# A change to a kernel

A Trainium2 kernel in raw Bass. Each change is traced through the code before it is run; then its result is given, and at the end why.

## The inputs

From the reference program:

~~~python
D_MODEL = 1024
BATCH = 1
SEQ = 256
DEPTH = 2
N_MIXERS = 2
N_A_LAYERS = (DEPTH + N_MIXERS - 1) // N_MIXERS
N_B_LAYERS = DEPTH // N_MIXERS
HG_HEADS = 8
HG_DK = D_MODEL // HG_HEADS
HG_DV = D_MODEL // HG_HEADS
HG_CHUNK = 128
LRU_WIDTH = D_MODEL
LRU_BLOCKS = 4
LRU_BW = LRU_WIDTH // LRU_BLOCKS
CONV_W = 4
CONV_LEFT = 2
LRU_C = 8.0
PEER_HEADS = 8
PEER_NKEYS = 128
PEER_NEXPERTS = PEER_NKEYS * PEER_NKEYS
PEER_DQ = 256
PEER_TOPK = 16
PEER_BLOCK = 128
EPS = 1e-6
DEEPNORM_ALPHA = (2 * DEPTH) ** 0.25
DEEPNORM_BETA = (8 * DEPTH) ** -0.25
LN_EPS = 1e-5
RMS_EPS = 1e-6
NUM_BUCKETS = 32
REL_MAX_DIST = 2048
REL_HEADS = 4
GDN_HEADS = 6
GDN_DK = 128
GDN_DV = 128
GDN_CONV = 4
GDN_CHUNK = 64
GDN_QK = GDN_HEADS * GDN_DK
GDN_V = GDN_HEADS * GDN_DV
SWA_CONFIGS = ((128, 1), (512, 4), (2048, 16))
SWA_GROUPS = len(SWA_CONFIGS)
SWA_HEADS = 4
SWA_HEAD_DIM = 64
SWA_BLOCK = 128
SWA_QKV = SWA_GROUPS * SWA_HEADS * SWA_HEAD_DIM
SWA_OUT = SWA_HEADS * SWA_HEAD_DIM
def setup_inputs(seed=0):
    out = dict(first_inputs(seed))
    for name, value in second_inputs(seed + 1).items():
        if name != "x":
            out[name + "_2"] = value
    return out
def setup_inputs(seed=0):
    import zlib
    import numpy as np
    out = dict(_drawn_inputs(seed))
    spreads = {}
    factors = {'norm_g': 2.822,
     'hg_norm_g': 7.714,
     'lru_b_a': 8.0,
     'lru_b_x': 8.0,
     'rel_bias_2': 5.798,
     'gdn_norm_w_2': 5.396,
     'diff_lambda_2': 8.0,
     'diff_norm_w_2': 7.075,
     'gla_b_gate_2': 7.167,
     'gla_norm_w_2': 7.266,
     'ffn_conv_b_2': 6.584}
    for name, (base, spread) in spreads.items():
        noise = np.random.default_rng([zlib.crc32(name.encode()), seed]).standard_normal(out[name].shape)
        drawn = base * np.exp(spread * noise) if base else spread * noise
        out[name] = jnp.asarray(drawn.astype(out[name].dtype))
    for name, factor in factors.items():
        out[name] = (out[name] * factor).astype(out[name].dtype)
    return out
~~~

## The kernel

This version passes the check below. Parts that the changes do not touch are left out, as marked.

~~~python
import math
from contextlib import ExitStack
import numpy as np
# ... lines 4 to 9 stand in the diff
AX = mybir.AxisListType
P = 128
T = 256
# ... lines 13 to 19 stand in the diff
PEER_HEADS = 8
NKEYS = 128
TOPK = 16
EARLY = 52
MAIN = NKEYS - EARLY
# ... lines 25 to 39 left out
DIAGONAL, CROSS = PAIR_LEVELS, PAIR_LEVELS + 1
# ... lines 41 to 56 left out
    at, out = 0, {}
# ... lines 58 to 61 left out
STREAM = [
    ("hg_in", 5 * DC), ("hg_out", DC), ("wq0", 2 * PEER_HEADS), ("keys0", 2),
    ("early0", EARLY), ("experts0", 2 * MAIN), ("late0", EARLY),
    ("lru_in", 2 * DC), ("lru_gates", 8), ("lru_out", DC),
    ("wq1", 2 * PEER_HEADS), ("keys1", 2),
    ("early1", EARLY), ("experts1", 2 * MAIN), ("late1", EARLY),
    ("even_in", 42), ("even_out", DC), ("up0", 2 * FC), ("down0", FC),
# ... lines 69 to 75 stand in the diff
    def up(self, sem, by=1):
        self.count[id(sem)] = self.count.get(id(sem), 0) + by
        return self.count[id(sem)]
# ... lines 79 to 84 left out
def build(nc, tiles, ada_in, x_in, params_in, consts_in, small_in, masks_in, lam_in, bias_in, skew, out):
# ... lines 86 to 89 left out
    with ctx:
        def sb(name, cols, dt=F32):
            return ctx.enter_context(nc.sbuf_tensor(name, [P, cols], dt))
        sems = {}
        def sem(name):
# ... lines 95 to 112 stand in the diff
        PA = ctx.enter_context(nc.psum_tensor("PA", [P, 4 * 512], F32))
        PB = ctx.enter_context(nc.psum_tensor("PB", [P, 4 * 512], F32))
        def p(name, i=0, n=None):
            at, size = pcol[name]
            return par[:, at + i:at + i + (size if n is None else n)]
        def c(name, i=0, n=None):
            at, size = ccol[name]
            return con[:, at + i:at + i + (size if n is None else n)]
        def big(at, n):
            return BIG[:, at:at + n]
        def chunks(ap, t=T):
# ... lines 124 to 129 stand in the diff
        taken = sem("product_taken")
        PRODUCTS = [("hg_in", 5 * DC), ("hg_out", DC), ("wq0", 16), ("lru_in", 16), ("lru_out", DC),
                    ("wq1", 16), ("even_in", 42), ("even_out", DC), ("up0", 2 * FC),
                    ("odd_in", 24), ("odd_out", DC), ("up1", 2 * FC)]
        product_at, _ = columns(PRODUCTS)
# ... lines 135 to 137 left out
        for d in range(2):
            HG.append(dict(chunks=DC, heads=HG_HEADS, v_made=d == 1,
# ... lines 140 to 143 left out
                           vt=big(100 * T, DC * T)))
        ADA_RING, ADA_SUMS = big(40 * T, DC * TILE), big(72 * T, 12 * D)
# ... lines 146 to 185 left out
        def _(sp):
            w = Tally()
            sp.dma_start(par[:, :], params_in).then_inc(sem("params_loaded"), 16)
            sp.dma_start(X[:, :], x_in).then_inc(sem("x_loaded"), 16)
            sp.dma_start(con[:, :], consts_in).then_inc(sem("consts_loaded"), 16)
            sp.dma_start(SM[:, :], small_in).then_inc(sem("small_loaded"), 16)
            def load(s, n):
# ... lines 193 to 202 stand in the diff
        @block.tensor
        def _(pe):
# ... lines 205 to 224 stand in the diff
                q0 = product_at[name][0]
# ... lines 226 to 232 stand in the diff
                    ins.then_inc(tile_done, 1)
                loop(n, body, peel=1 if q0 == 0 else 0)
            def all_taken(name):
                q0, n = product_at[name]
                pe.wait_ge(taken, q0 + n)
# ... lines 238 to 259 left out
            def decay_attention(cfg):
# ... lines 261 to 274 left out
                for lev in range(CROSS + 1):
                    dst = (PB, PA)[lev % 2]
# ... lines 277 to 291 left out
                vt, at_, ax = cfg["vt"], cfg["at"], cfg["ax"]
# ... lines 293 to 303 left out
            def peer(layer):
# ... lines 305 to 307 left out
                r0, n = STREAM_AT[f"keys{layer}"]
                for i in range(n):
# ... lines 310 to 316 left out
                    ins.then_inc(tile_done, 1)
                pe.wait_ge(sem("key_scores"), TT * (layer + 1))
                r0, n = STREAM_AT[f"early{layer}"]
                e0 = layer * EARLY
# ... lines 321 to 327 stand in the diff
                    ins.then_inc(tile_done, 1)
                loop(n, early, peel=1)
# ... lines 330 to 336 left out
                g0 = layer * 64
                def group(r, it):
                    pe.wait_ge(sem("onehots_ready"), it * 4 + (g0 + r + 1))
                    if not isinstance(it, int) or g0 + r >= 4:
                        pe.wait_ge(sem("gates_folded"), it * 4 + (g0 + r - 3))
# ... lines 342 to 345 left out
                    ins.then_inc(sem("gates_psum"), 1)
                for r in range(4):
                    group(r, 0)
                with pe.Fori(1, 16) as it:
                    for r in range(4):
                        group(r, it)
                pe.wait_ge(sem("gates_folded"), g0 + 64)
# ... lines 353 to 393 stand in the diff
                pe.wait_ge(sem("ffn_hidden_ready"), w.up(sem("ffn_hidden_ready")))
                for k in range(n):
                    wt = tile(r0 + k)
                    for m in range(DC):
                        ins = mm(PA[:, m * T:(m + 1) * T], wt[:, m * P:(m + 1) * P],
                                 big(k * T, T), start=k == 0 and m % 2 == 0, stop=k == n - 1,
                                 skip_group_check=True)
                    ins.then_inc(tile_done, 1)
# ... lines 402 to 407 left out
            def even_mixer():
# ... lines 409 to 434 left out
                for h in range(GDN_HEADS):
                    if h >= 2:
                        pe.wait_ge(sem("decay_taken"), w.up(sem("decay_taken")))
                    dst = PB[:, (h % 2) * 512:(h % 2) * 512 + T]
# ... lines 439 to 448 left out
                for i, (a, b) in enumerate((("k", "k"), ("k", "q"))):
                    for j, (s, t) in enumerate(((0, 0), (0, 1), (1, 1))):
                        n = i * 3 + j
                        dst = (PA, PB)[n % 2]
# ... lines 453 to 508 left out
                pe.wait_ge(sem("head_squares"), w.up(sem("head_squares")))
# ... lines 510 to 520 left out
            def attend(keys, kind):
                n = 0
                for h in range(4):
# ... lines 524 to 530 stand in the diff
                            for g in range(SWA_GROUPS):
                                at = (g * 2 + h // 2) * T
                                ins = mm(S_[:, g * T:(g + 1) * T],
                                         e["qb"][lo:lo + SWA_DH, at + t * P:at + (t + 1) * P],
                                         e["kb"][lo:lo + SWA_DH, at:at + T], start=True, stop=True)
                        else:
                            e = ODD
                            for i in range(2):
                                lo = i * 64
# ... lines 540 to 553 stand in the diff
                            for i in range(nk):
                                g, kc = i // TT, i % TT
                                vt = ((g * 2 + h // 2) * TT + kc) * P + lo
                                ins = mm(o, e["vbt"][:, vt:vt + SWA_DH], e["probt"][:, i * P:(i + 1) * P],
                                         start=i == 0, stop=i == nk - 1)
                        else:
                            o = PB[:, (n % 4) * 512:(n % 4) * 512 + P]
# ... lines 561 to 570 stand in the diff
                all_taken("odd_in")
                for k in range(DC):
                    ins = mm(PB[0:GATE_RANK, 0:T],
# ... lines 574 to 584 left out
                pe.wait_ge(sem("head_squares"), w.up(sem("head_squares")))
# ... lines 586 to 594 left out
                pe.wait_ge(sem("head_squares"), w.up(sem("head_squares")))
# ... lines 596 to 611 left out
            pe.wait_ge(sem("head_squares"), w.up(sem("head_squares")))
# ... lines 613 to 625 left out
            r0, n = STREAM_AT["lru_gates"]
# ... lines 627 to 663 left out
        def _(act):
            w = Tally()
            fn = nc.scalar.activation
            def all_taken(name):
                q0, n = product_at[name]
                act.wait_ge(taken, q0 + n)
            def evacuate(name, dst, func=ACT.Identity, first=0, last=None):
                q0, n = product_at[name]
                r0 = STREAM_AT[name][0]
# ... lines 673 to 679 left out
                full = (last - first) // 8
# ... lines 681 to 684 left out
                else:
                    full = 0
# ... lines 687 to 706 left out
            def decay_attention(cfg):
                n = cfg["heads"] * T
                act.wait_ge(sem("decay_vt_psum"), w.up(sem("decay_vt_psum")))
                fn(cfg["vt"], PA[:, 0:n], ACT.Identity).then_inc(sem("decay_vt_ready"), 1)
# ... lines 711 to 717 left out
            def peer(layer):
                evacuate(f"wq{layer}", big(0, 16 * T))
                r0, n = STREAM_AT[f"keys{layer}"]
# ... lines 721 to 726 stand in the diff
                        act.wait_ge(tile_done, it * 8 + (r0 + i + 1))
                        fn(BIG[:, bass.ds(it * (8 * T) + (MAIN + i) * T, T)],
                           PB[:, (i % 4) * 512:(i % 4) * 512 + T],
                           ACT.Gelu_apprx_tanh).then_inc(sem("early_gelu"), 1)
                    full = (last - first) // 8
# ... lines 732 to 742 left out
                fn(slots[:, :].rearrange("p (j t c) -> p t j c", j=3, t=TT),
                   PA[:, 0:6 * P].rearrange("p (t j c) -> p t j c", j=3, t=TT),
                   ACT.Identity).then_inc(sem("slots_ready"), 1)
                g0 = layer * 64
                gates = chunks(BIG[:, :])
                def group(r, it):
                    act.wait_ge(sem("gates_psum"), it * 4 + (g0 + r + 1))
                    fn(gates[:, 0:MAIN, bass.ds(it * 16 + r * 4, 4)],
                       PA[:, r * 512:(r + 1) * 512].rearrange("p (t j) -> p j t", t=4)[:, 0:MAIN, :],
                       ACT.Identity).then_inc(sem("gates_copied"), 1)
                with act.Fori(0, 16) as it:
# ... lines 754 to 768 stand in the diff
                fn(big(0, FC * T), big(0, FC * T), ACT.Silu).then_inc(sem("gate_silu"), 1)
            def attend(kind, e, dst_chunk):
# ... lines 771 to 790 stand in the diff
                            at = (6 + h // 2) * T + t * P
                        else:
                            rows, at = slice(0, P), h * T + t * P
                        ins = fn(e["mix"][rows, at:at + P], PB[rows, (n % 4) * 512:(n % 4) * 512 + P],
                                 ACT.Identity)
# ... lines 796 to 802 stand in the diff
                qkv = big(0, 18 * T)
                act.wait_ge(taken, product_at["even_in"][0] + 42)
# ... lines 805 to 845 left out
                for lev in range(1, PAIR_LEVELS):
# ... lines 847 to 849 left out
                    fn(e["p2"], PB[:, 0:12 * P], ACT.Identity).then_inc(sem("inv_p2_ready"), 1)
                act.wait_ge(sem("delta0_psum"), w.up(sem("delta0_psum")))
                fn(e["d0"], PA[:, 0:6 * P], ACT.Identity).then_inc(sem("delta0_ready"), 1)
                act.wait_ge(sem("delta1_psum"), w.up(sem("delta1_psum")))
                fn(e["d1"], PA[:, 0:6 * P], ACT.Identity).then_inc(sem("delta1_ready"), 1)
                act.wait_ge(sem("gdn_out_psum"), w.up(sem("gdn_out_psum")))
                fn(e["mix"][:, 0:6 * T], PB[:, 0:6 * T], ACT.Identity).then_inc(sem("heads_ready"), 1)
                head_norm(e["mix"][:, 0:6 * T], e["sq"], 6)
                act.wait_ge(sem("swa_vt_psum"), w.up(sem("swa_vt_psum")))
                fn(e["vbt"], PA[:, 0:12 * P], ACT.Identity).then_inc(sem("swa_vt_ready"), 1)
                attend("swa", e, 6)
            def odd_mixer():
# ... lines 862 to 864 left out
                fn(e["gd"][0:GATE_RANK, :], PB[0:GATE_RANK, 0:T], ACT.Identity).then_inc(sem("gd_ready"), 1)
                act.wait_ge(taken, product_at["odd_in"][0] + 24)
# ... lines 867 to 876 left out
                fn(e["vct"], PA[:, 0:8 * P], ACT.Identity).then_inc(sem("diff_vt_ready"), 1)
# ... lines 878 to 884 stand in the diff
            act.wait_ge(sem("params_loaded"), w.up(sem("params_loaded"), 16))
# ... lines 886 to 918 left out
            r0, n = STREAM_AT["lru_gates"]
            for i in range(n):
                d, kind, half = i // 4, (i // 2) % 2, i % 2
# ... lines 922 to 955 left out
        def _(dve):
            w = Tally()
            v = nc.vector
            tt, ts, stt = v.tensor_tensor, v.tensor_scalar, v.scalar_tensor_tensor
# ... lines 960 to 962 left out
            def loop(n, body):
                full = n // 8
                if full >= 2:
                    with dve.Fori(0, full) as it:
                        for i in range(8):
                            body(i, it)
                else:
                    full = 0
                for i in range(8 * full, n):
                    body(i, 0)
# ... lines 973 to 1095 left out
            def decay_attention(cfg):
# ... lines 1097 to 1101 left out
                def diff(lev):
                    size = 2 << lev if lev < DIAGONAL else T
# ... lines 1104 to 1107 left out
                v.memset(cfg["at"], 0.0).then_inc(sem("dve_step"), 1)
# ... lines 1109 to 1148 left out
                    dve.wait_ge(sem("dve_step"), w.up(sem("dve_step")))
            def peer(layer):
# ... lines 1151 to 1156 stand in the diff
                    dve.wait_ge(sem("dve_step"), w.up(sem("dve_step")))
                    s = VAL.rearrange("p (h s a) -> p h s a", s=2, a=TOPK)
# ... lines 1159 to 1164 left out
                    v.tensor_scalar(low, cpos, 15, None, ALU.bitwise_and).then_inc(sem("dve_step"), 1)
                    dve.wait_ge(sem("dve_step"), w.up(sem("dve_step")))
                    v.tensor_copy(HIGH_F, high)
                    v.tensor_copy(LOW_F, low).then_inc(sem("dve_step"), 1)
# ... lines 1169 to 1183 left out
                    tt(gt, cv, wide(cv[:, :, 0:1], P, nh, TOPK), ALU.subtract).then_inc(sem("gate_diff"), 1)
# ... lines 1185 to 1192 left out
                g0 = layer * 64
                def group(r, it):
                    if not isinstance(it, int) or g0 + r >= 2:
                        dve.wait_ge(sem("gates_psum"), it * 4 + (g0 + r - 1))
# ... lines 1197 to 1205 left out
                def fold(g, it):
                    dve.wait_ge(sem("gates_copied"), it * 4 + (g0 + g + 1))
                    dst = gates[:, MAIN:, bass.ds(it * 16 + g * 4, 4)]
# ... lines 1209 to 1211 left out
                dve.wait_ge(sem("early_gelu"), (layer + 1) * EARLY)
# ... lines 1213 to 1216 left out
                with dve.Fori(1, 16) as it:
                    for r in range(4):
                        group(r, it)
# ... lines 1220 to 1234 stand in the diff
                convolve(f"up{i}", 2 * FC, BIG[:, :], lambda tap: wt[tap], [-2, -1, 0], [0] * 3,
                         p("ffn_conv_b", i * 44, 44))
# ... lines 1237 to 1240 left out
                add_sums(f"down{i}")
            def attend(kind, e):
                groups = 3 if kind == "swa" else 2
# ... lines 1244 to 1255 stand in the diff
                            v.reduce_max(stat[:, 0:1], e["prob"], AX.X).then_inc(sem("dve_step"), 1)
                            dve.wait_ge(sem("dve_step"), w.up(sem("dve_step")))
                            n = 1
                        else:
                            tt(pr, pr, over(e["neg"][:, t * T:(t + 1) * T], 2), ALU.add).then_inc(sem("dve_step"), 1)
                            dve.wait_ge(sem("dve_step"), w.up(sem("dve_step")))
# ... lines 1262 to 1281 stand in the diff
                convolve("even_in", 18, BIG[:, :],
                         lambda tap: p("gdn_conv_w", tap * 18, 18), [-3, -2, -1, 0], [0] * 4, None)
# ... lines 1284 to 1331 left out
                for i in range(2):
                    for j in range(3):
# ... lines 1334 to 1337 left out
                        if i == 0:
                            dst = chunks(e["m01"], P) if j == 1 else mt[:, :, 0 if j == 0 else 1, :]
                        else:
                            dst = chunks((e["qk0"], e["qk01"], e["qk1"])[j], P)
# ... lines 1342 to 1362 left out
                tt(y3, over(ident, 12), ct3, ALU.subtract).then_inc(sem("dve_step"), 1)
# ... lines 1364 to 1376 left out
                vt = e["vt"].rearrange("p (h t c) -> p h t c", t=TT, c=P)
                for h in range(GDN_HEADS):
                    ins = stt(e["r1"][:, h * P:(h + 1) * P], PB[:, h * P:(h + 1) * P],
                              e["nbeta"][:, 6 + h:7 + h], vt[:, h, 1, :], ALU.mult, ALU.add)
                ins.then_inc(sem("carry_ready"), 1)
                head_norm(e["mix"][:, 0:6 * T], e["sq"], 6, lambda h: p("gdn_norm_w"), e["z"])\
# ... lines 1383 to 1389 stand in the diff
                dve.wait_ge(sem("gate_psum"), w.up(sem("gate_psum")))
                for i in range(2):
                    ins = ts(e["g1"][:, i * T:(i + 1) * T], PB[:, 512 + i * 512:512 + i * 512 + T],
# ... lines 1393 to 1397 left out
                stt(e["g1"], e["g1"], 0.0, e["g2"], ALU.min, ALU.subtract).then_inc(sem("dve_step"), 1)
                dve.wait_ge(sem("dve_step"), w.up(sem("dve_step")))
                ts(GLA["e"], e["g1"], 1.0 / GLA_TAU, None, ALU.mult)
                ts(GLA["q"], GLA["q"], GLA_DK ** -0.5, None, ALU.mult).then_inc(sem("dve_step"), 1)
# ... lines 1402 to 1413 left out
                v.tensor_reduce(stat[:, 6:8], lv[:, :, 0, :], AX.X, ALU.add).then_inc(sem("lam_sums"), 1)
                dve.wait_ge(sem("lam_exp"), w.up(sem("lam_exp")))
                tt(stat[:, 4:5], stat[:, 9:10], stat[:, 8:9], ALU.subtract).then_inc(sem("dve_step"), 1)
                dve.wait_ge(sem("dve_step"), w.up(sem("dve_step")))
                ts(stat[:, 4:5], stat[:, 4:5], -LAM_INIT, None, ALU.add).then_inc(sem("dve_step"), 1)
# ... lines 1419 to 1539 left out
        def _(pool):
# ... lines 1541 to 1575 left out
def constants():
# ... lines 1577 to 1582 left out
    parts = {
        "ident": eye, "ones": ones, "mean_d": ones / D, "mean_head": ones / P,
        "iota": np.tile(i, (P, 1)), "iota16": np.tile(np.arange(TOPK), (P, 1)),
        "tri": s <= t, "strict": s < t, "pairs": np.concatenate(pairs, 1),
        "eps": np.tile([1e-6, 1e-5], (P, 1)), "zero": np.zeros((P, P)),
# ... lines 1588 to 1604 left out
    low = np.concatenate([m.T for m in pairs], 1)
# ... lines 1606 to 1608 left out
def tiles_of(w):
    k, m = w.shape
    return w.reshape(k // P, P, m // P, P).transpose(2, 1, 0, 3).reshape(m // P, P, -1)
def column_chunks(v):
    return v.reshape(-1, P).T
# ... lines 1614 to 1620 stand in the diff
    for l in range(2):
        put(f"wq{l}", tiles_of(a["peer_w_q"][l]))
        put(f"keys{l}", a["peer_keys"][l].reshape(2, 8, NKEYS, P).transpose(0, 3, 1, 2).reshape(2, P, TILE))
# ... lines 1624 to 1633 stand in the diff
        put(f"down{l}", a["ffn_w_down_2"][l].reshape(FC, P, D))
# ... lines 1635 to 1656 left out
    cols = {n: column_chunks(x) for n, x in vec.items()}
    for n in ("gdn_dt_bias", "gdn_a_log"):
        cols[n] = np.repeat(a[n + "_2"].reshape(1, GDN_HEADS), P, 0)
    for n, size in PARAMS:
# ... lines 1661 to 1673 left out
    return {"tiles": tiles, "ada": ada, "x": x, "params": params, "consts": consts, "small": small, "masks": masks,
            "lam": lam, "bias": bias.reshape(P, -1)}
ORDER = ["tiles", "ada", "x", "params", "consts", "small", "masks", "lam", "bias"]
# ... lines 1677 to 1688 left out
~~~

## The check

Each version is built for the chip and then run in the instruction-level simulator with its race detector on. The run must end, and the outputs must be finite and agree with the reference within bounds. A version can fail by a data race, a semaphore race, a deadlock, NaN or inf, wrong values, a read of memory that it has not written, or a refusal by the build. The simulator fills memory that was never written with NaN and refuses most reads of bytes that still belong to an earlier tile.

## Change 1, to the kernel above

~~~diff
--- before.py
+++ after.py
@@ -4,6 +4,7 @@
 import concourse.bass as bass
 from concourse import mybir
 F32 = mybir.dt.float32
+F32R = mybir.dt.float32r
 U32 = mybir.dt.uint32
 ALU = mybir.AluOpType
 ACT = mybir.ActivationFunctionType
@@ -13,7 +14,9 @@
 TT = T // P
 D = 1024
 DC = D // P
-RING = 8
+RING = 4
+UNROLL = 8
+HALF = 512
 TILE = 1024
 HG_HEADS = 8
 LRU_BLOCKS = 4
@@ -69,7 +72,11 @@
     ("odd_in", 24), ("odd_out", DC), ("up1", 2 * FC), ("down1", FC),
 ]
 STREAM_AT, STREAM_USED = columns(STREAM)
-STREAM_TILES = -(-STREAM_USED // RING) * RING
+SPLIT_TILES = 2 * MAIN + EARLY
+def split_at(layer, k):
+    return 2 * (layer * SPLIT_TILES + k)
+def down_at(j):
+    return 3 + 2 * j if j < MAIN - 2 else MAIN + j
 class Tally:
     def __init__(self):
         self.count = {}
@@ -95,18 +102,28 @@
             if name not in sems:
                 sems[name] = ctx.enter_context(nc.semaphore(name))
             return sems[name]
+        def overlaid(name, cols, *others):
+            with nc.sbuf_tensor(name, [P, cols], F32) as whole:
+                pass
+            parts = [sb(n, size, F32R) for n, size in others]
+            if cols > sum(size for _, size in others):
+                sb(name + "_rest", cols - sum(size for _, size in others))
+            return whole, *parts
         X = sb("X", DC * T)
-        H = sb("H", DC * T)
+        H, w_high = overlaid("H", DC * T, ("w_high", 2 * TILE))
+        h_high = sb("h_high", DC * T, F32R)
+        h_low = sb("h_low", DC * T, F32R)
         ring = sb("ring", RING * TILE)
         BIG = sb("BIG", 128 * T)
         par = sb("par", n_params)
         con = sb("con", n_consts)
         mod = sb("mod", 2 * 6 * DC)
         coef = sb("coef", 112)
-        slots = sb("slots", 3 * T)
-        onehot_a = sb("onehot_a", 2 * 4 * P)
-        onehot_b = sb("onehot_b", 2 * 4 * P)
-        act_v = sb("act_v", 4 * T)
+        slots, a_low = overlaid("slots", 3 * T, ("a_low", 2 * T))
+        onehots, w_low = overlaid("onehots", 2 * 2 * 4 * P, ("w_low", 2 * TILE))
+        onehot_a, onehot_b = onehots[:, 0:2 * 4 * P], onehots[:, 2 * 4 * P:]
+        act_v = sb("act_v", 2 * T)
+        a_high = sb("a_high", 2 * T, F32R)
         inv = sb("inv", T)
         SM = sb("SM", n_small)
         stat = sb("stat", 16)
@@ -124,6 +141,10 @@
             return ap.rearrange("p (c t) -> p c t", t=t)
         ident = c("ident")
         TMP = big(120 * T, DC * T)
+        def tile_half(ap, k, b):
+            return ap[:, (k % 2) * TILE + b * HALF:(k % 2) * TILE + (b + 1) * HALF]
+        def pair(ap, j):
+            return ap[:, (j % 2) * T:(j % 2 + 1) * T]
         loaded = [sem(f"tile_loaded_{i}") for i in range(RING)]
         tile_done = sem("tile_done")
         ada_loaded = [sem(f"ada_loaded_{i}") for i in range(DC)]
@@ -193,10 +214,25 @@
                 sp.dma_start(ring[:, s * TILE:(s + 1) * TILE], tiles[n]).then_inc(loaded[s], 16)
             for s in range(RING):
                 load(s, s)
-            with sp.Fori(1, STREAM_TILES // RING) as it:
-                for s in range(RING):
-                    sp.wait_ge(tile_done, it * RING + (s - RING + 1))
-                    load(s, it * RING + s)
+            def reload(n, it, layer=None):
+                if layer is None:
+                    sp.wait_ge(tile_done, it * RING + (n + 1))
+                else:
+                    k = n - STREAM_AT[f"experts{layer}"][0]
+                    sp.wait_ge(sem("low_ready"), it * (2 * RING) + split_at(layer, k + 1))
+                load(n % RING, it * RING + (n + RING))
+            starts = [(0, None)]
+            for l in range(2):
+                starts += [(STREAM_AT[f"experts{l}"][0], l), (sum(STREAM_AT[f"late{l}"]), None)]
+            for (n0, layer), (n1, _) in zip(starts, starts[1:] + [(STREAM_USED, None)]):
+                n1 = min(n1, STREAM_USED - RING)
+                if n0 < n1:
+                    full = (n1 - n0) // RING
+                    with sp.Fori(0, full) as it:
+                        for s in range(RING):
+                            reload(n0 + s, it, layer)
+                    for n in range(n0 + RING * full, n1):
+                        reload(n, 0, layer)
             sp.wait_ge(sem("result_ready"), w.up(sem("result_ready")))
             sp.dma_start(out, X[:, :]).then_inc(sem("result_stored"), 16)
             sp.wait_ge(sem("result_stored"), w.up(sem("result_stored"), 16))
@@ -205,20 +241,20 @@
             w = Tally()
             mm = nc.tensor.matmul
             def tile(n, it=0):
-                pe.wait_ge(loaded[n % RING], (it + (n // RING + 1)) * 16)
+                pe.wait_ge(loaded[n % RING], it * (16 * UNROLL // RING) + (n // RING + 1) * 16)
                 return ring[:, (n % RING) * TILE:(n % RING + 1) * TILE]
             def loop(n, body, peel=0):
-                full = n // RING
+                full = n // UNROLL
                 if full < 2 + (peel > 0):
                     for i in range(n):
                         body(i, 0)
                     return
-                for i in range(RING * peel):
+                for i in range(UNROLL * peel):
                     body(i, 0)
                 with pe.Fori(peel, full) as it:
-                    for i in range(RING):
+                    for i in range(UNROLL):
                         body(i, it)
-                for i in range(RING * full, n):
+                for i in range(UNROLL * full, n):
                     body(i, 0)
             def linear(name, src):
                 r0, n = STREAM_AT[name]
@@ -226,7 +262,7 @@
                 def body(i, it):
                     wt = tile(r0 + i, it)
                     if not isinstance(it, int) or q0 + i >= 4:
-                        pe.wait_ge(taken, it * RING + (q0 + i - 3))
+                        pe.wait_ge(taken, it * UNROLL + (q0 + i - 3))
                     for k in range(DC):
                         ins = mm(product_slot(q0 + i), wt[:, k * P:(k + 1) * P],
                                  src[:, k * T:(k + 1) * T], start=k == 0, stop=k == DC - 1)
@@ -321,7 +357,7 @@
                 def early(i, it):
                     ut = tile(r0 + i, it)
                     if not isinstance(it, int) or e0 + i >= 4:
-                        pe.wait_ge(sem("early_gelu"), it * RING + (e0 + i - 3))
+                        pe.wait_ge(sem("early_gelu"), it * UNROLL + (e0 + i - 3))
                     for k in range(DC):
                         ins = mm(PB[:, (i % 4) * 512:(i % 4) * 512 + T], ut[:, k * P:(k + 1) * P],
                                  H[:, k * T:(k + 1) * T], start=k == 0, stop=k == DC - 1)
@@ -353,41 +389,49 @@
                 for b in range(4):
                     mm(PA[:, b * 512:(b + 1) * 512], c("zero", 0, P), wide(c("zero", 0, 1), P, 512),
                        start=True, stop=False, skip_group_check=True)
-                r0, n = STREAM_AT[f"experts{layer}"]
-                w0 = layer * MAIN
-                def up(r, i, it):
-                    ut = tile(r0 + i, it)
-                    for k in range(DC):
-                        ins = mm(PB[:, (r % 4) * 512:(r % 4) * 512 + T], ut[:, k * P:(k + 1) * P],
-                                 H[:, k * T:(k + 1) * T], start=k == 0, stop=k == DC - 1)
-                    ins.then_inc(tile_done, 1)
-                def down(r, i, it):
-                    vt = tile(r0 + i, it)
-                    pe.wait_ge(sem("gated_ready"), it * 4 + (w0 + r + 1))
-                    for m in range(DC):
-                        ins = mm(PA[:, m * T:(m + 1) * T], vt[:, m * P:(m + 1) * P],
-                                 act_v[:, (r % 4) * T:(r % 4 + 1) * T], start=False, stop=False,
-                                 skip_group_check=True)
-                    ins.then_inc(tile_done, 1)
-                up(0, 0, 0)
-                with pe.Fori(0, MAIN // 4 - 1) as it:
-                    for r in range(4):
-                        up(r + 1, 1 + 2 * r, it)
-                        down(r, 2 + 2 * r, it)
-                j0 = MAIN - 4
-                for r in range(4):
-                    if r < 3:
-                        up(r + 1, 2 * j0 + 1 + 2 * r, 0)
-                    down(j0 + r, 2 * j0 + 2 + 2 * r if r < 3 else n - 1, 0)
-                r1, n1 = STREAM_AT[f"late{layer}"]
-                def late(i, it):
-                    vt = tile(r1 + i, it)
-                    for m in range(DC):
-                        ins = mm(PA[:, m * T:(m + 1) * T], vt[:, m * P:(m + 1) * P],
-                                 BIG[:, bass.ds(it * (RING * T) + (MAIN + i) * T, T)], start=False,
-                                 stop=i == n1 - 1, skip_group_check=True)
-                    ins.then_inc(tile_done, 1)
-                loop(n1, late)
+                pe.wait_ge(sem("h_split"), w.up(sem("h_split")))
+                def passes(dst, k, b, at, high, low, start, stop):
+                    lhs_h = tile_half(w_high, k, b)[:, at * P:(at + 1) * P]
+                    lhs_l = tile_half(w_low, k, b)[:, at * P:(at + 1) * P]
+                    mm(dst, lhs_l, high, start=start, stop=False, skip_group_check=True)
+                    mm(dst, lhs_h, low, start=False, stop=False, skip_group_check=True)
+                    return mm(dst, lhs_h, high, start=False, stop=stop, skip_group_check=True)
+                def up(j, k, it=0):
+                    for b in range(2):
+                        pe.wait_ge(sem("low_ready"), it * 16 + (split_at(layer, k) + b + 1))
+                        for q in range(4):
+                            m = 4 * b + q
+                            ins = passes(PB[:, (j % 4) * 512:(j % 4) * 512 + T], k, b, q,
+                                         h_high[:, m * T:(m + 1) * T], h_low[:, m * T:(m + 1) * T],
+                                         m == 0, m == DC - 1)
+                        ins.then_inc((sem("mid_tile"), tile_done)[b], 1)
+                def down(j, k, it=0, step=16):
+                    pe.wait_ge(sem("gated_ready"), it * 4 + (layer * NKEYS + j + 1))
+                    for b in range(2):
+                        pe.wait_ge(sem("low_ready"), it * step + (split_at(layer, k) + b + 1))
+                        for q in range(4):
+                            m = 4 * b + q
+                            ins = passes(PA[:, m * T:(m + 1) * T], k, b, q, pair(a_high, j),
+                                         pair(a_low, j), False, j == NKEYS - 1)
+                        ins.then_inc((sem("mid_tile"), tile_done)[b], 1)
+                up(0, 0)
+                up(1, 1)
+                steps = (MAIN - 2) // 4
+                with pe.Fori(0, steps) as it:
+                    for j in range(4):
+                        up(j + 2, 2 + 2 * j, it)
+                        down(j, down_at(j), it)
+                for j in range(4 * steps, MAIN - 2):
+                    up(j + 2, 2 + 2 * j)
+                    down(j, down_at(j))
+                down(MAIN - 2, down_at(MAIN - 2))
+                down(MAIN - 1, down_at(MAIN - 1))
+                steps = EARLY // 4
+                with pe.Fori(0, steps - 1) as it:
+                    for j in range(MAIN, MAIN + 4):
+                        down(j, down_at(j), it, 8)
+                for j in range(NKEYS - 4, NKEYS):
+                    down(j, down_at(j))
             def conv_ffn(i):
                 linear(f"up{i}", X)
                 r0, n = STREAM_AT[f"down{i}"]
@@ -524,7 +568,7 @@
                     for t in range(TT):
                         S_, W_ = PA[:, 0:1024], PA[:, 1024:2048]
                         if n >= 1:
-                            pe.wait_ge(sem(kind + "_scores_taken"), w.up(sem(kind + "_scores_taken")))
+                            pe.wait_ge(sem("attention_scores_taken"), w.up(sem("attention_scores_taken")))
                         if kind == "swa":
                             e = EVEN
                             lo = (h % 2) * SWA_DH
@@ -540,14 +584,14 @@
                                 ins = mm(S_[:, i * 512:i * 512 + T],
                                          e["qc"][lo:lo + 64, h * T + t * P:h * T + (t + 1) * P],
                                          e["kc"][lo:lo + 64, h * T:(h + 1) * T], start=True, stop=True)
-                        ins.then_inc(sem(kind + "_scores"), 1)
-                        pe.wait_ge(sem(kind + "_weights"), w.up(sem(kind + "_weights")))
+                        ins.then_inc(sem("attention_scores"), 1)
+                        pe.wait_ge(sem("attention_weights"), w.up(sem("attention_weights")))
                         nk = keys // P
                         for i in range(nk):
                             ins = nc.tensor.transpose(W_[:, i * P:(i + 1) * P],
                                                       e["prob"][:, i * P:(i + 1) * P], ident)
-                        ins.then_inc(sem(kind + "_wt_psum"), 1)
-                        pe.wait_ge(sem(kind + "_wt_ready"), w.up(sem(kind + "_wt_ready")))
+                        ins.then_inc(sem("attention_wt_psum"), 1)
+                        pe.wait_ge(sem("attention_wt_ready"), w.up(sem("attention_wt_ready")))
                         if kind == "swa":
                             lo = (h % 2) * SWA_DH
                             o = PB[lo:lo + SWA_DH, (n % 4) * 512:(n % 4) * 512 + P]
@@ -561,10 +605,10 @@
                             for i in range(nk):
                                 ins = mm(o, e["vct"][:, (h * TT + i) * P:(h * TT + i + 1) * P],
                                          e["probt"][:, i * P:(i + 1) * P], start=i == 0, stop=i == nk - 1)
-                        ins.then_inc(sem(kind + "_out_psum"), 1)
+                        ins.then_inc(sem("attention_out_psum"), 1)
                         n += 1
-                pe.wait_ge(sem(kind + "_scores_taken"), w.up(sem(kind + "_scores_taken")))
-                pe.wait_ge(sem(kind + "_done"), w.up(sem(kind + "_done")))
+                pe.wait_ge(sem("attention_scores_taken"), w.up(sem("attention_scores_taken")))
+                pe.wait_ge(sem("attention_done"), w.up(sem("attention_done")))
             def odd_mixer():
                 e = ODD
                 linear("odd_in", X)
@@ -721,6 +765,7 @@
                 act.wait_ge(tile_done, r0 + n)
                 for t, src in enumerate((PA, PB)):
                     fn(KEY_SCORES[t], src[:, :], ACT.Identity).then_inc(sem("key_scores"), 1)
+                fn(h_high[:, :], H[:, :], ACT.Identity).then_inc(sem("h_high"), 1)
                 r0, n = STREAM_AT[f"early{layer}"]
                 def early(first, last):
                     def body(i, it):
@@ -754,15 +799,45 @@
                     for r in range(4):
                         group(r, it)
                 r0, n = STREAM_AT[f"experts{layer}"]
-                def gelu(r, i, it):
-                    act.wait_ge(tile_done, it * 8 + (r0 + i + 1))
-                    fn(act_v[:, r * T:(r + 1) * T], PB[:, r * 512:r * 512 + T],
+                act.wait_ge(sem("h_split"), w.up(sem("h_split")))
+                act.wait_ge(tile_done, r0)
+                def high(k, it=0, step=8):
+                    n = r0 + k
+                    act.wait_ge(loaded[n % RING], it * (16 * step // RING) + (n // RING + 1) * 16)
+                    for b in range(2):
+                        if k >= 2 and b == 0:
+                            act.wait_ge(sem("mid_tile"), it * step + (layer * SPLIT_TILES + k - 1))
+                        if k >= 2 and b == 1:
+                            act.wait_ge(tile_done, it * step + (r0 + k - 1))
+                        at = (n % RING) * TILE + b * HALF
+                        fn(tile_half(w_high, k, b), ring[:, at:at + HALF],
+                           ACT.Identity).then_inc(sem("high_ready"), 1)
+                def gelu(j, k, it=0):
+                    act.wait_ge(tile_done, it * 8 + (r0 + k + 1))
+                    if j >= 2:
+                        act.wait_ge(sem("gated_ready"), it * 4 + (layer * NKEYS + j - 1))
+                    fn(pair(act_v, j), PB[:, (j % 4) * 512:(j % 4) * 512 + T],
                        ACT.Gelu_apprx_tanh).then_inc(sem("gelu_ready"), 1)
-                for r in range(4):
-                    gelu(r, max(0, 2 * r - 1), 0)
-                with act.Fori(1, MAIN // 4) as it:
-                    for r in range(4):
-                        gelu(r, 2 * r - 1, it)
+                def column(j, it=0):
+                    high(2 * j, it)
+                    gelu(j, 2 * j - 2, it)
+                    high(2 * j + 1, it)
+                high(0)
+                high(1)
+                high(2)
+                gelu(0, 0)
+                high(3)
+                gelu(1, 1)
+                steps = (MAIN - 2) // 4
+                with act.Fori(0, steps) as it:
+                    for j in range(2, 6):
+                        column(j, it)
+                for j in range(4 * steps + 2, MAIN):
+                    column(j)
+                steps = EARLY // 4
+                with act.Fori(0, steps) as it:
+                    for k in range(2 * MAIN, 2 * MAIN + 4):
+                        high(k, it, 4)
             def conv_ffn(i):
                 q0, n = product_at[f"up{i}"]
                 act.wait_ge(taken, q0 + FC)
@@ -771,20 +846,20 @@
                 groups = 3 if kind == "swa" else 2
                 for h in range(4):
                     for t in range(TT):
-                        act.wait_ge(sem(kind + "_max"), w.up(sem(kind + "_max")))
+                        act.wait_ge(sem("attention_max"), w.up(sem("attention_max")))
                         if kind == "swa":
                             fn(e["prob"], e["prob"], ACT.Exp, bias=stat[:, 0:1],
-                               accum_out=stat[:, 2:3]).then_inc(sem("swa_exp"), 1)
+                               accum_out=stat[:, 2:3]).then_inc(sem("attention_exp"), 1)
                         else:
                             for i in range(2):
                                 fn(e["prob"][:, i * T:(i + 1) * T], e["prob"][:, i * T:(i + 1) * T],
                                    ACT.Exp, bias=stat[:, i:i + 1],
-                                   accum_out=stat[:, 2 + i:3 + i]).then_inc(sem("diff_exp"), 1)
-                        act.wait_ge(sem(kind + "_wt_psum"), w.up(sem(kind + "_wt_psum")))
+                                   accum_out=stat[:, 2 + i:3 + i]).then_inc(sem("attention_exp"), 1)
+                        act.wait_ge(sem("attention_wt_psum"), w.up(sem("attention_wt_psum")))
                         nk = TT * (3 if kind == "swa" else 1)
                         fn(e["probt"], PA[:, 1024:1024 + nk * P],
-                           ACT.Identity).then_inc(sem(kind + "_wt_ready"), 1)
-                        act.wait_ge(sem(kind + "_out_psum"), w.up(sem(kind + "_out_psum")))
+                           ACT.Identity).then_inc(sem("attention_wt_ready"), 1)
+                        act.wait_ge(sem("attention_out_psum"), w.up(sem("attention_out_psum")))
                         n = h * TT + t
                         if kind == "swa":
                             rows = slice((h % 2) * SWA_DH, (h % 2 + 1) * SWA_DH)
@@ -796,7 +871,7 @@
                         if n < 7:
                             ins.then_inc(sem("act_step"), 1)
                             act.wait_ge(sem("act_step"), w.up(sem("act_step")))
-                ins.then_inc(sem(kind + "_done"), 1)
+                ins.then_inc(sem("attention_done"), 1)
             def even_mixer():
                 e = EVEN
                 evacuate("even_in", big(18 * T, 24 * T), first=18)
@@ -878,7 +953,7 @@
                 act.wait_ge(sem("lam_sums"), w.up(sem("lam_sums")))
                 fn(stat[:, 8:10], stat[:, 6:8], ACT.Exp).then_inc(sem("lam_exp"), 1)
                 attend("diff", e, 0)
-                act.wait_ge(sem("diff_done"), 1)
+                act.wait_ge(sem("attention_done"), 2)
                 squares(e["mix"][:, 0:4 * T], e["sq"], "head_squares")
                 act.wait_ge(sem("head_means"), w.up(sem("head_means")))
                 fn(e["sq"], PA[:, 0:4 * T], ACT.Sqrt, bias=c("eps", 0, 1)).then_inc(sem("head_roots"), 1)
@@ -1151,6 +1226,9 @@
                 nh, hk = PEER_HEADS, PEER_HEADS * TOPK
                 idx, cpos, high, low = (x.bitcast(U32) for x in (IDX, CPOS, HIGH, LOW))
                 dve.wait_ge(sem("key_scores"), w.up(sem("key_scores"), TT))
+                dve.wait_ge(sem("h_high"), w.up(sem("h_high")))
+                tt(h_low[:, :], H[:, :], h_high[:, :].bitcast(F32), ALU.subtract)\
+                    .then_inc(sem("h_split"), 1)
                 for t in range(TT):
                     top16(KEY_SCORES[t], SPARE, 2 * nh, NKEYS, VAL, idx)
                     v.tensor_copy(IDX_F, idx).then_inc(sem("dve_step"), 1)
@@ -1220,15 +1298,55 @@
                         fold(r - 2, it)
                 fold(62, 0)
                 fold(63, 0)
-                w0 = layer * MAIN
-                def gated(r, it):
-                    dve.wait_ge(sem("gelu_ready"), it * 4 + (w0 + r + 1))
-                    a = act_v[:, r * T:(r + 1) * T]
-                    tt(a, a, BIG[:, bass.ds(it * (4 * T) + r * T, T)], ALU.mult)\
+                r0, n = STREAM_AT[f"experts{layer}"]
+                dve.wait_ge(sem("gates_psum"), g0 + 64)
+                def low(k, it=0, step=8):
+                    n = r0 + k
+                    for b in range(2):
+                        dve.wait_ge(sem("high_ready"), it * (2 * step) + (split_at(layer, k) + b + 1))
+                        at = (n % RING) * TILE + b * HALF
+                        tt(tile_half(w_low, k, b), ring[:, at:at + HALF], tile_half(w_high, k, b).bitcast(F32),
+                           ALU.subtract).then_inc(sem("low_ready"), 1)
+                def split_gated(j, a, it=0, step=4):
+                    if j >= 2:
+                        dve.wait_ge(tile_done, it * step + (r0 + down_at(j - 2) + 1))
+                    v.tensor_copy(pair(a_high, j), a).then_inc(sem("gated_high"), 1)
+                    dve.wait_ge(sem("gated_high"), it * 4 + (layer * NKEYS + j + 1))
+                    tt(pair(a_low, j), a, pair(a_high, j).bitcast(F32), ALU.subtract)\
                         .then_inc(sem("gated_ready"), 1)
-                with dve.Fori(0, MAIN // 4) as it:
-                    for r in range(4):
-                        gated(r, it)
+                def gated(j, it=0):
+                    dve.wait_ge(sem("gelu_ready"), it * 4 + (layer * MAIN + j + 1))
+                    a = pair(act_v, j)
+                    tt(a, a, BIG[:, bass.ds(it * (4 * T) + j * T, T)], ALU.mult).then_inc(sem("gated"), 1)
+                    dve.wait_ge(sem("gated"), it * 4 + (layer * MAIN + j + 1))
+                    split_gated(j, a, it, 8)
+                def column(j, it=0):
+                    low(2 * j, it)
+                    low(2 * j + 1, it)
+                    gated(j, it)
+                def late(j, it=0):
+                    low(down_at(j), it, 4)
+                    split_gated(j, BIG[:, bass.ds(it * (4 * T) + j * T, T)], it)
+                low(0)
+                low(1)
+                low(2)
+                gated(0)
+                low(3)
+                gated(1)
+                steps = (MAIN - 2) // 4
+                with dve.Fori(0, steps) as it:
+                    for j in range(2, 6):
+                        column(j, it)
+                for j in range(4 * steps + 2, MAIN):
+                    column(j)
+                for j in range(MAIN, MAIN + 2):
+                    late(j)
+                steps = (EARLY - 2) // 4
+                with dve.Fori(0, steps) as it:
+                    for j in range(MAIN + 2, MAIN + 6):
+                        late(j, it)
+                for j in range(MAIN + 2 + 4 * steps, NKEYS):
+                    late(j)
                 add_sums(f"late{layer}", modulation(layer, 1, 2))
             def conv_ffn(i):
                 wt = [p("ffn_conv_w", i * 132 + tap * 44, 44) for tap in range(3)]
@@ -1244,12 +1362,12 @@
                 pr = chunks(e["prob"])
                 for h in range(4):
                     for t in range(TT):
-                        dve.wait_ge(sem(kind + "_scores"), w.up(sem(kind + "_scores")))
+                        dve.wait_ge(sem("attention_scores"), w.up(sem("attention_scores")))
                         bias = over(e["bias"][:, (t * 4 + h) * T:(t * 4 + h + 1) * T], groups)
                         src = chunks(PA[:, 0:3 * T]) if kind == "swa" else chunks(PA[:, 0:1024], 512)[:, :, 0:T]
                         stt(pr, src, SWA_DH ** -0.5, bias, ALU.mult, ALU.add)\
-                            .then_inc(sem(kind + "_scores_taken"), 1)
-                        dve.wait_ge(sem(kind + "_scores_taken"), w.up(sem(kind + "_scores_taken")))
+                            .then_inc(sem("attention_scores_taken"), 1)
+                        dve.wait_ge(sem("attention_scores_taken"), w.up(sem("attention_scores_taken")))
                         if kind == "swa":
                             tt(e["prob"], e["prob"], e["neg"][:, t * 3 * T:(t + 1) * 3 * T], ALU.add).then_inc(sem("dve_step"), 1)
                             dve.wait_ge(sem("dve_step"), w.up(sem("dve_step")))
@@ -1262,20 +1380,20 @@
                             v.reduce_max(stat[:, 0:2], pr, AX.X).then_inc(sem("dve_step"), 1)
                             dve.wait_ge(sem("dve_step"), w.up(sem("dve_step")))
                             n = 2
-                        ts(stat[:, 0:n], stat[:, 0:n], -1.0, None, ALU.mult).then_inc(sem(kind + "_max"), 1)
-                        dve.wait_ge(sem(kind + "_exp"), w.up(sem(kind + "_exp"), n))
+                        ts(stat[:, 0:n], stat[:, 0:n], -1.0, None, ALU.mult).then_inc(sem("attention_max"), 1)
+                        dve.wait_ge(sem("attention_exp"), w.up(sem("attention_exp"), n))
                         v.reciprocal(stat[:, 2:2 + n], stat[:, 2:2 + n]).then_inc(sem("dve_step"), 1)
                         dve.wait_ge(sem("dve_step"), w.up(sem("dve_step")))
                         if kind == "swa":
                             ts(e["prob"], e["prob"], stat[:, 2:3], None, ALU.mult)\
-                                .then_inc(sem("swa_weights"), 1)
+                                .then_inc(sem("attention_weights"), 1)
                         else:
                             tt(stat[:, 3:4], stat[:, 3:4], stat[:, 4:5], ALU.mult).then_inc(sem("dve_step"), 1)
                             dve.wait_ge(sem("dve_step"), w.up(sem("dve_step")))
                             ts(pr[:, 0, :], pr[:, 0, :], stat[:, 2:3], None, ALU.mult).then_inc(sem("dve_step"), 1)
                             dve.wait_ge(sem("dve_step"), w.up(sem("dve_step")))
                             stt(pr[:, 0, :], pr[:, 1, :], stat[:, 3:4], pr[:, 0, :], ALU.mult, ALU.add)\
-                                .then_inc(sem("diff_weights"), 1)
+                                .then_inc(sem("attention_weights"), 1)
             def even_mixer():
                 e = EVEN
                 dve.wait_ge(sem("bias_rows_stored"), w.up(sem("bias_rows_stored"), 16))
@@ -1383,7 +1501,7 @@
                     .then_inc(sem("gdn_done"), 1)
                 dve.wait_ge(sem("attention_tables_loaded"), w.up(sem("attention_tables_loaded"), 48))
                 attend("swa", e)
-                dve.wait_ge(sem("swa_done"), w.up(sem("swa_done")))
+                dve.wait_ge(sem("attention_done"), w.up(sem("attention_done")))
                 add_product("even_out")
             def odd_mixer():
                 e = ODD
@@ -1614,7 +1732,7 @@
 def lay_out(a):
     a = {k: np.asarray(v) for k, v in a.items()}
     f = np.float32
-    tiles = np.zeros((STREAM_TILES, P, TILE), f)
+    tiles = np.zeros((STREAM_USED, P, TILE), f)
     def put(name, arr):
         at, n = STREAM_AT[name]
         tiles[at:at + n] = arr
@@ -1624,10 +1742,10 @@
         at, n = STREAM_AT[f"experts{l}"]
         up = a["peer_u"][l].reshape(NKEYS, NKEYS, DC, P).transpose(1, 3, 2, 0)
         down = a["peer_v"][l].reshape(NKEYS, NKEYS, D).transpose(1, 0, 2)
-        tiles[at] = up[0].reshape(P, TILE)
-        tiles[at + 1:at + n - 2:2] = up[1:MAIN].reshape(MAIN - 1, P, TILE)
-        tiles[at + 2:at + n - 1:2] = down[:MAIN - 1]
-        tiles[at + n - 1] = down[MAIN - 1]
+        tiles[at:at + 2] = up[:2].reshape(2, P, TILE)
+        tiles[at + 2:at + n - 2:2] = up[2:MAIN].reshape(MAIN - 2, P, TILE)
+        for j in range(MAIN):
+            tiles[at + down_at(j)] = down[j]
         put(f"early{l}", up[MAIN:].reshape(EARLY, P, TILE))
         put(f"late{l}", down[MAIN:])
         put(f"up{l}", tiles_of(a["ffn_w_up_2"][l]))
~~~

### Trace

1. The diff, in its order.
- F32R added; RING 8→4, UNROLL 8, HALF 512; STREAM_TILES dropped for STREAM_USED; `split_at`, `down_at` added.
- SBUF: `overlaid` puts w_high over H, a_low over slots, w_low over onehots; h_high, h_low, a_high new; act_v 4T→2T.
- SP: reload in five segments, gated by `tile_done` or `low_ready`.
- PE: `tile` and `loop` use UNROLL; peer up/down become three F32R passes on PB/PA, with `mid_tile`.
- ACT: `h_high`, `high`, `gelu`, `column`. DVE: `h_split`, `low`, `split_gated`, `late`.
- Attention semaphores swa_*/diff_* merge into attention_*.
- Host layout of experts tiles altered.

2. Tile numbering. MAIN is 76, so experts has 152 tiles and SPLIT_TILES is 204. `down_at`: j=0→3, 73→149, 74→150, 75→151, 76→152, 127→203. Up column c≥2 sits at 2c-2, so 75→148. The host writes `at + 2:at + n - 2:2`, offsets 2..148, 74 tiles for `up[2:MAIN]`. PE order is 0, 1, 2, 3, 4, 5 … 148, 149, 150, 151, 152…203, so `tile_done` stays equal to the stream index.

3. Does SP follow that? Offsets: experts0 at 118, late0 270..321, experts1 at 424, late1 to 627. The segments 0–118, 118–322, 322–424, 424–628 and 628–end give 29 trips+2, 51, 25+2, 51. Inside layer 0, tile 118+k+4 is loaded at `low_ready` ≥ 2(k+1), which is both halves of tile k; a trip adds 8. `low` waits on `high_ready`, so both ring readers are done, and PE no longer reads the ring there. One slot never has two loads in flight on its semaphore. Slots are static inside every loop, since steps 8 and 4 are multiples of RING.

4. `tile`: a trip of 8 tiles is two loads per slot, `16 * UNROLL // RING` = 32. In ACT `high`, step 8 gives 32 and the late step 4 gives 16. Both match.

5. Can w_high be overwritten early? `high(k)` half 0 waits `mid_tile` ≥ layer*204+k-1, meaning tile k-2 has its first half done; half 1 waits `tile_done` ≥ r0+k-1, tile k-2 whole. PE reached that through `low_ready`, so DVE had read w_high too. `low(k)` inherits the same order through `high_ready`. k=0,1 rest on `act.wait_ge(tile_done, r0)`, which also ends PE's early reads of H, while `h_split` ends DVE's read. No reader is left behind.

6. w_low over onehots: 2048 columns each. DVE waits `gates_psum` ≥ g0+64 before `low(0)`, so PE has read the last onehots. a_low over slots is written after that same wait; the last onehots, built from slots, had to be complete for PE's last group. The parts are allocated right after the scope of `whole` closes, in equal sizes (768 = 512 + 256 rest). Whether the builder accepts the old handle rests on its allocator; scoped allocation frees the bytes that the next tensors take.

7. Space: ring −4096 columns, h_high and h_low +4096, act_v −512, a_high +512. Net zero.

8. Deadlock at the start? ACT: high0, high1, high2 (needs PE up0 half 0, needs low0), gelu0, high3 (needs tile 1), gelu1, high4 (tile 2), gelu2, high5 (tile 3 = down0, needs gated0 and low3). DVE: low0, low1, low2, gated0, low3, gated1, low4, low5, gated2. gated2 waits tile 3, which needs low3, already issued. Middle, column j: high(2j+1) needs down(j-2), whose gated came in an earlier column; gated(j) needs tile 2j-1, whose low is earlier. No cycle closes.

9. Tail: 18 trips cover columns 2..73, then 74 and 75. gated(75) waits tile 149. late(76) waits tile 150 = down(74), late(77) tile 151. DVE's late loop runs 78..125 in 12 trips, step 4, then 126 and 127. ACT does 13 trips for 152..203. PE does 12 trips for 76..123 and then 124..127; `stop` is set only at 127. All counts end at 204 tiles and 128 `gated_ready` per layer.

10. PB banks: up(c) reuses the bank of c-4. PE has passed the `gated_ready` wait of down(c-3), which implies gelu(c-4). For up(0), DVE had waited `early_gelu` before the `low_ready` increment. PA: banks are zeroed by a start matmul, then accumulated with start=False; fold(63) had waited `gates_copied`. Each PB bank holds one group. The Trainium skill's PSUM page makes such accumulation add where the bits are set, and the zero matmul sets all 512 columns.

11. act_v: gelu(j) waits gated_ready of j-2, so its DVE reads ended. a_high/a_low wait down(j-2). Same-engine read-after-write: the Trainium skill's VectorE page says the DRAIN does not make it safe; `gated` and `gated_high` are each waited. `late` reads BIG columns that DVE's `fold` wrote: is that ordered? PE waits `gates_folded` g0+64 before its expert passes, and DVE waits their `tile_done` in `split_gated` from j=2 on. It is ordered.

12. F32R operands: both matmul sides are F32R, each written by ACT or DVE under that dtype; subtractions read them by bitcast F32. high·high, low·high and high·low keep nearly full fp32 accuracy. Outputs are fp32 in PSUM.

13. h_high: ACT writes after key tiles of its layer; layer 0's PE reads finished before. PE and ACT each wait `h_split` 1, then 2.

14. Attention merge: `attention_scores_taken` is raised 8 per call and PE waits 7+1. `attention_exp` reaches 8, then rises by 2 per block, and the Tally uses n. `attention_done` is 1 after swa, and ACT waits for 2 after diff. The calls are ordered, so no second increment meets a first wait.

15. Omitted lines: `add_sums`, the next write of H, and possible other users of act_v do not stand in the diff; no fault can be read from them.

16. The counts close at first, middle and last trips. The riskiest access is ACT's w_high write over H, closed by `act.wait_ge(tile_done, r0)` with `h_split`. The remaining doubt is the overlaid handles. The forecast is a pass.

Verdict before the run: it passes the check (chance of passing: 80 in 100).

### Result

The version passed the check.

## Why change 1 passed

A near version failed with a data race:

~~~text
RaceCondition: Single-core race (core 0)
READ(BIG) without proper synchronization with prior op WRITE(BIG) which is Activation instruction #1582, but this READ is only synchronized with Activation instructions through #1581.
Prior Instruction I-7720 : ACT Activation wait:S[attention_out_psum]>=16 out=[dt.float32@BIG_set+18816:[[32768, 128], [1, 128]]] in=[dt.float32@PB_set+1536:[[2048, 128], [1, 128]], 0, 1, 0] func=ActivationFunctionType.Identity  update:S[attention_done]++1
[cut]
~~~

From that version to this one:

~~~diff
--- before.py
+++ after.py
@@ -954,5 +954,5 @@
                 fn(stat[:, 8:10], stat[:, 6:8], ACT.Exp).then_inc(sem("lam_exp"), 1)
                 attend("diff", e, 0)
-                act.wait_ge(sem("attention_done"), 1)
+                act.wait_ge(sem("attention_done"), 2)
                 squares(e["mix"][:, 0:4 * T], e["sq"], "head_squares")
                 act.wait_ge(sem("head_means"), w.up(sem("head_means")))
~~~

The easiest place to break is the merged `attention_done` semaphore. Before the change, `swa_done` and `diff_done` each reached 1, and ACT's literal wait for 1 on `diff_done` was exact. Now both `attend` calls raise one semaphore through `ins.then_inc(sem("attention_done"), 1)`: it is 1 after swa and 2 after diff. `act.wait_ge(sem("attention_done"), 2)` is therefore the value that covers the diff call.

Inside `attend`, blocks with `n < 7` are followed by an `act_step` wait. The eighth copy into `e["mix"]` has only the `attention_done` increment. With the near version's `act.wait_ge(sem("attention_done"), 1)`, swa's old increment already meets the wait.

The near run's message fits this. The unsynchronized write is I-7720, which waits `attention_out_psum` ≥ 16 (8 + 8), reads PB at 1536 = (7 % 4) * 512 and raises `attention_done`. That is diff's last copy. The reader is likely `squares(e["mix"][:, 0:4 * T], ...)`, since its name is cut off.

The deciding rule comes from the code and the message: a merged counter needs a cumulative target, and the checker wants a wait behind the write. The simulator pass settles nothing about the chip; that was not run.

The trace in hindsight. The forecast was right. Step 14 decided it on the near version's point: it counts `attention_done` as 1 after swa and has ACT wait for 2 after diff. It did not say what that 2 protects, the last copy into `e["mix"]`, which has no `act_step` wait, and step 16 ranked the w_high write over H as riskier. Step 6 left the overlaid handles to the allocator; the result settles that the build and simulator accept them. Step 15 rested on left-out lines, as did the claim in step 14 that the calls are ordered; the passing run raised no fault there.

To carry over. When two semaphores used one after the other are merged into one, recount every literal wait on them as a cumulative value, and check whether the last write of the second phase has any other wait behind it.
